# A change to a kernel

A Trainium2 kernel in raw Bass. Each change is traced through the code before it is run; then its result is given, and at the end why.

## The inputs

From the reference program:

~~~python
D_MODEL = 1024
BATCH = 1
SEQ = 256
DEPTH = 2
GRID_W = 64
CTX_LEN = 256
EPS = 1e-6
MLSTM_HEADS = 8
MLSTM_DQK = 64
MLSTM_DV = 64
MLSTM_CONV = 3
MLSTM_CHUNK = 64
DIFF_HEADS = 4
DIFF_DQK = 64
DIFF_DV = 128
ROPE_BASE = 10000.0
Q_BLOCK = 128
CONV_WIDTH = 31
D_FF = 2816
N_EXPERTS = 8
TOP_K = 2
D_FF_EXPERT = 2816
MOE_BLOCK = 128
MQK = MLSTM_HEADS * MLSTM_DQK
MV = MLSTM_HEADS * MLSTM_DV
MG = 4 * MLSTM_HEADS
DQK = DIFF_HEADS * 2 * DIFF_DQK
DVW = DIFF_HEADS * DIFF_DV
OFF_MQ = 0
OFF_MK = OFF_MQ + MQK
OFF_MV = OFF_MK + MQK
OFF_MO = OFF_MV + MV
OFF_MG = OFF_MO + MV
OFF_DQ = OFF_MG + MG
OFF_DK = OFF_DQ + DQK
OFF_DV = OFF_DK + DQK
IN0_WIDTH = OFF_DV + DVW
MIX0_WIDTH = MV + DVW
F32 = jnp.float32
CHUNK = 64
N_MIXERS = 2
MIX_WIDTH = D_MODEL // 2
SGU_CHUNK = 128
SGU_HEADS = 4
SGU_HEAD_DIM = MIX_WIDTH // SGU_HEADS
CONV_WIDTH_2 = 3
N_MEM = 256
XA_HEADS = 4
XA_HEAD_DIM = MIX_WIDTH // XA_HEADS
N_EXPERTS_2 = 16
N_GROUPS = 4
GROUP_SIZE = N_EXPERTS_2 // N_GROUPS
def setup_inputs(seed=0):
    out = dict(first_inputs(seed))
    for name, value in second_inputs(seed + 1).items():
        if name != "x":
            out[name + "_2"] = value
    return out
def setup_inputs(seed=0):
    import zlib
    import numpy as np
    out = dict(_drawn_inputs(seed))
    spreads = {}
    factors = {'sgu_ln_g_2': 5.386, 'sgu_ln_b_2': 15.381, 'sgu_b_2': 8.0}
    for name, (base, spread) in spreads.items():
        noise = np.random.default_rng([zlib.crc32(name.encode()), seed]).standard_normal(out[name].shape)
        drawn = base * np.exp(spread * noise) if base else spread * noise
        out[name] = jnp.asarray(drawn.astype(out[name].dtype))
    for name, factor in factors.items():
        out[name] = (out[name] * factor).astype(out[name].dtype)
    return out
~~~

## The kernel

This version passes the check below. Parts that the changes do not touch are left out, as marked.

~~~python
from contextlib import ExitStack
import numpy as np
import concourse.bass as bass
from concourse import mybir
P = 128
F32 = mybir.dt.float32
ALU = mybir.AluOpType
ACT = mybir.ActivationFunctionType
AX = mybir.AxisListType
D = 1024
KC = D // P
T = 256
TT = T // P
NCH = 512
# ... lines 15 to 21 left out
GS = NE2 // NG
NSTEP2 = (D // 2) // FSTEP
MH, MD = 8, 64
DH, DQ, DV = 4, 64, 128
XH = 4
TAPS = 31
EPS = 1e-6
LN_EPS = 1e-5
LAM_INIT = 0.8 - 0.6
ALPHA = 4 ** 0.25
GR = 40
# ... lines 33 to 37 left out
class Moe:
# ... lines 39 to 43 left out
        self.before = {}
# ... lines 45 to 52 left out
    def pieces(self, r):
        return [divmod(4 * r + g, 3) for g in range(4)]
    def home(self, i, c):
        return divmod(3 * i + c, 4)
# ... lines 57 to 68 left out
MOES = (MOE1, MOEA, MOEB)
for _name in MOE1.counts():
    for _i, _m in enumerate(MOES):
        _m.before[_name] = sum(o.counts()[_name] for o in MOES[:_i])
# ... lines 73 to 79 stand in the diff
        nonlocal pos
        s = pos % RING
        g_at[name] = (s, filled[s])
        filled[s] += 1
# ... lines 84 to 90 left out
    for n in GAP3 + ["pa0", "pg0", "pa1", "pg1"] + LATE + MEMORY + GAP4 + ["pw2_0", "kv1_1", "pw2_1"] + GAP5:
# ... lines 92 to 94 left out
        put(n)
    blocks_follow()
    for n in ["zb0", "zb1", "zb2", "zb3", "woB0", "woB1"]:
        put(n)
# ... lines 99 to 113 stand in the diff
    return FILL[NFILL * i // SLOTS:NFILL * (i + 1) // SLOTS] if 0 <= i < SLOTS else []
def lagged(chunks):
    out = []
    for i, f in enumerate(chunks):
        out += [f] + ([f"{chunks[i - 1]}T"] if i else [])
    return out + [f"{chunks[-1]}T"]
def plan_banks():
    names = [f"mod0_{c}" for c in range(4)] + [f"mod0_{c}T" for c in range(4)]
    names += ["dq0", "dq1", "dk0", "dk1", "dkc0", "dkc1", "dv0", "dv1", "dvc0", "dvc1", "ig", "fg"]
    names += ["mk0", "mk1", "mkc0", "mkc1", "mq0", "mq1"]
# ... lines 124 to 130 stand in the diff
    names += ["kv0k0", "kv0k1", "kv0v0", "kv0v1", "kv1k0", "kv1k1"]
    names += lagged(GAP4) + ["kv1v0"] + [f"pw2{n}{t}" for n in range(2) for t in range(TT)]
    names += lagged(GAP5) + ["kv1v1", "rt1", "pos1"]
    names += [f"za{n}{j}" for n in range(3) for j in range(2)] + ["sguT"]
# ... lines 135 to 139 left out
def two_blocks(nc, A, out):
    g_at = plan_stream()
    bank_of = plan_banks()
    with ExitStack() as ctx:
# ... lines 144 to 146 left out
        def sem(name):
            if name not in sems:
                sems[name] = ctx.enter_context(nc.semaphore(name))
            return sems[name]
        ring = sb("ring", [P, RING, KC, NCH])
        dreg = sb("dreg", [P, RING * 2 * D])
        arena = sb("arena", [P, 5664])
        X = sb("X", [P, TT, D])
        XN = sb("XN", [P, TT, D])
        TOK = sb("TOK", [P, TT, D])
        wide = sb("wide", [P, 8 * D])
# ... lines 158 to 169 left out
        GP = carve(wide, 0, 2, D)
        T1 = carve(wide, 2 * D, KC, T)
        RS = carve(wide, 4 * D, 4, D)
# ... lines 173 to 180 left out
        sm = sb("sm", [P, 512])
# ... lines 182 to 185 left out
        gates = sb("gates", [P, TT, NE2 + GS])
# ... lines 187 to 197 left out
        dring = carve(dreg, 0, RING, 2, D)
# ... lines 199 to 203 left out
        vaug = carve(arena, 0, 4, MH, MD + 1)
        osig = carve(arena, 2080, TT, NCH)
# ... lines 206 to 208 left out
        RSf = RS[:, :, :].rearrange("p a n -> p (a n)")
# ... lines 210 to 212 left out
        HR = carve(RSf, 1024, MH, 4, MD + 1)
        T2f = T2[:, :, :].rearrange("p k t -> p (k t)")
        SEL = carve(T2f, 0, 2 * MH, P)
        XNf = XN[:, :, :].rearrange("p t n -> p (t n)")
# ... lines 217 to 220 left out
        GCt = sb("GCt", [P, 6, GR])
# ... lines 222 to 233 left out
        XGS = {"1": carve(wide, 2 * D, KC, NE1 * CAP), "A": carve(wide, D, KC, NG * CAP), "B": carve(wide, D, KC, NG * CAP)}
        XG2 = carve(wide, 2 * D, KC, P)
        PMG = arena[:, 4096:4096 + 1536]
        HQ = carve(RB[:, :, :].rearrange("p a n -> p (a n)"), 0, 4, 2, P)
        YS = carve(T2f, 0, D)
        PMS = carve(T2f, D, 2, 2 * P)
        PTM = carve(T2f, D + 4 * P, 4, P)
        PM2 = carve(T2f, D, 2, P)
        PTM2 = carve(T2f, D + 4 * P, 2, P)
# ... lines 243 to 274 left out
        for i, n in enumerate(["mq", "mk", "mv", "mo"]):
            wsrc[n] = chunk(win, i * NCH)
        wsrc["gates"] = chunk(win, 2048, 32)
        for i, n in enumerate(["dq", "dk", "dv"]):
            wsrc[n] = chunk(win, 2080 + i * NCH)
        for c in range(2):
            wsrc[f"wo{c}"] = chunk(A["l0_w_out"], c * NCH)
            wsrc[f"pa{c}"] = chunk(A["l1_conv_pw1_w"], c * NCH)
            wsrc[f"pg{c}"] = chunk(A["l1_conv_pw1_w"], D + c * NCH)
# ... lines 284 to 293 left out
        last_output.update(dq="dq1", dk="dkc1", dv="dvc1", gates="fg", mk="mkc1", mq="mq1", mv="mvc1", mo="mo1")
# ... lines 295 to 299 left out
        def row(v, n):
            return v.rearrange("(a n) -> a n", a=1).broadcast_to([P, n])
# ... lines 302 to 330 left out
        def _(sp):
# ... lines 332 to 353 left out
            def load(name):
                s, n = g_at[name]
                slot_free(s)
                w = 32 if name == "gates" else NCH
                sp.dma_start(ring[:, s, :, 0:w], wsrc[name]).then_inc(sem(f"chunk_in{s}"), 16)
                holder[s] = name
            def dense_loads(w1, w3, w2):
                for st in range(NSTEP):
                    s = st % RING
                    f = slice(st * FSTEP, (st + 1) * FSTEP)
# ... lines 364 to 375 left out
            def expert_loads(m, w1, w3, w2, updated):
                def columns(i):
                    b, q = divmod(i, m.steps)
                    e, st = divmod(q, m.halves)
                    return b * m.experts + e, slice(st * FSTEP, (st + 1) * FSTEP)
# ... lines 381 to 410 left out
            def second_loads(m, w1, w3, w2):
                with sp.If(spilled(sp, m) > 0):
                    with sp.Fori(0, m.bins) as b:
                        for r in range(2):
                            with sp.Fori(0, m.steps // unrolled(m)) as c:
                                for h in range(unrolled(m)):
                                    f = bass.ds(c * FSTEP, FSTEP) if m is MOE1 else slice(h * FSTEP, (h + 1) * FSTEP)
# ... lines 418 to 422 left out
                                    sp.dma_start(dring[:, 0, :, :], w2(b, c)[f, :].rearrange("(j p) n -> p j n", p=P)).then_inc(
                                        sem(f"second_in{m.name}"), 16)
                    sp.wait_ge(sem(f"baton{m.name}"), 1 + 2 * m.bins * baton_bin(m))
            load("mod0_0")
# ... lines 427 to 433 stand in the diff
            for n in GAP3 + ["pa0", "pg0", "pa1", "pg1"] + LATE + MEMORY + GAP4 + ["pw2_0", "kv1_1", "pw2_1"] + GAP5:
                load(n)
            expert_loads(MOE1, lambda e: A["l1_moe_w1"][e], lambda e: A["l1_moe_w3"][e], lambda e: A["l1_moe_w2"][e], 3)
            second_loads(MOE1, lambda b, c: A["l1_moe_w1"][b], lambda b, c: A["l1_moe_w3"][b], lambda b, c: A["l1_moe_w2"][b])
# ... lines 438 to 447 left out
            sp.dma_start(out[0].rearrange("(t p) d -> p t d", p=P), X[:, :, :]).then_inc(sem("stored"), 16)
            sp.wait_ge(sem("stored"), 16)
        @block.gpsimd
        def _(pool):
            cnt = {}
            def step(ins, name="pool_step"):
                cnt[name] = cnt.get(name, 0) + 1
                ins.then_inc(sem(name), 1)
                pool.wait_ge(sem(name), cnt[name])
# ... lines 457 to 475 left out
            pool.dma_start(RS[:, 0, 0:NCH], row(A["l0_mlstm_norm_g"], NCH)).then_inc(sem("consts_in"), 16)
            pool.dma_start(RS[:, 0, NCH:D], row(A["l0_diff_norm_g"], NCH)).then_inc(sem("consts_in"), 16)
# ... lines 478 to 488 left out
            step(pool.memset(vaug[:, :, :, MD:MD + 1], 1.0))
            step(pool.memset(WG[:, 0:1, 0, 39:40], 0.0), "masks_made")
            gated = [0]
            def gate_rows(names):
                for f in names:
                    l, c = int(f[3]), int(f[5:])
                    if c not in (4, 5, 10, 11):
                        continue
                    if gated[0]:
                        pool.wait_ge(sem("rows_used"), gated[0])
                    h = c % 2
                    post = A[f"l{l}_mix_post_g"] if c < 6 else A[f"l{l}_ffn_post_g"]
# ... lines 501 to 507 stand in the diff
                    pool.dma_start(RS[:, s, lo:lo + n], row(a, n)).then_inc(sem("params_in"), 16)
            pool.wait_ge(sem("x_updated"), 1)
            pool.dma_start(TOK[:, :, :], A["mem_2"][0].rearrange("(t p) d -> p t d", p=P)).then_inc(sem("mem_loaded"), 16)
            rows_after(1, [(1, 0, A["l1_conv_ln_g"], D), (2, 0, A["l1_conv_ln_b"], D), (3, 0, A["l1_conv_pw2_b"], D)])
# ... lines 512 to 514 left out
            gate_rows(LATE + GAP5[:1])
            last = int(GAP5[1][5:])
# ... lines 517 to 519 left out
            wait_output(pool, GAP5[-1] + "T")
# ... lines 521 to 530 left out
            rows_after(4, [(0, 0, A["sgu_ln_g_2"][0], NCH), (0, NCH, A["sgu_ln_b_2"][0], NCH),
                           (1, 0, A["ln1_g_2"][0], D), (2, 0, A["ln1_b_2"][0], D), (3, 0, A["ln2_g_2"][0], D)])
            pool.dma_start(sguw, A["sgu_w_2"][0].rearrange("h i j -> i h j")).then_inc(sem("sgu_in"), 16)
            rows_after(5, [(0, 0, A["ln2_b_2"][0], D), (1, 0, A["ln1_g_2"][1], D), (2, 0, A["ln1_b_2"][1], D)])
            pool.wait_ge(sem("x_updated"), 6)
            step(pool.memset(hT2[:, :, 0:2], 0.0), "margins")
            rows_after(6, [(3, 0, A["ln2_g_2"][1], D), (0, 0, A["ln2_b_2"][1], D)])
        @block.tensor
        def _(pe):
# ... lines 540 to 572 left out
            def mod_job(name):
                w = chunk_in(name)
                o = bank_for(name)
                for r in range(2):
                    for g in range(4):
                        m = pe.matmul(o[QUAD * g:QUAD * (g + 1), :], CQ[:, 4 * r + g, :], w[:, 4 * r + g, :],
                                      start=r == 0, stop=r == 1)
                filled(m, name)
            def mod_turn(name):
                c = int(name[5:])
                i = MODS.index(name)
# ... lines 584 to 593 left out
            def mod_jobs(chunks):
                for i, f in enumerate(chunks):
                    mod_job(f)
                    if i:
                        mod_turn(chunks[i - 1])
                mod_turn(chunks[-1])
# ... lines 600 to 628 left out
            for c in range(3):
                mod_job(f"mod0_{c}")
            pe.wait_ge(sem("cols_read"), 1)
            pe.wait_ge(sem("normed"), 1)
            turn_job(XN)
            mod_job("mod0_3")
# ... lines 635 to 637 left out
            turn_job(TOK)
            wait_operand(1)
            w = chunk_in("dq")
            for t in range(TT):
                tok_unit(f"dq{t}", T1, t, w)
            w = chunk_in("dk")
            for t in range(TT):
                tok_unit(f"dk{t}", T1, t, w)
            for j in range(2):
                feat_unit(f"dkc{j}", T2, j, w, fresh=j == 0)
            w = chunk_in("dv")
            for t in range(TT):
                tok_unit(f"dv{t}", T1, t, w)
            for t in range(TT):
                tok_unit(f"dvc{t}", T2, t, w)
            chunk_in("gates")
# ... lines 654 to 660 left out
            w = chunk_in("mk")
            for j in range(2):
                feat_unit(f"mk{j}", T1, j, w)
            for j in range(2):
                feat_unit(f"mkc{j}", T2, j, w)
            w = chunk_in("mq")
            for j in range(2):
                feat_unit(f"mq{j}", T1, j, w)
            w = chunk_in("mv")
            for t in range(TT):
                tok_unit(f"mv{t}", T1, t, w)
            for t in range(TT):
                tok_unit(f"mvc{t}", T2, t, w)
            w = chunk_in("mo")
            for t in range(TT):
                m = tok_unit(f"mo{t}", T1, t, w)
            for i, n in enumerate("qk"):
                pe.wait_ge(sem("rotated"), i + 1)
                for b in range(2):
                    o = bank_for(f"d{n}T{b}")
                    for j in range(2):
                        for t in range(TT):
                            c = 2 * b + j
                            m = pe.transpose(o[:, j * T + t * P:j * T + (t + 1) * P],
                                             XN[:, t, i * NCH + c * P:i * NCH + (c + 1) * P], ident[:, :])
                    filled(m, f"d{n}T{b}")
            pe.wait_ge(sem("gate_rows"), 1)
# ... lines 688 to 694 left out
            def diff_scores(u):
                h, t = divmod(u, TT)
                if u:
                    pe.wait_ge(sem("diff_exp"), 2 * u)
                for i in range(2):
                    r = slice(i * DQ, (i + 1) * DQ)
# ... lines 701 to 709 left out
            def diff_values(u):
                h, t = divmod(u, TT)
# ... lines 712 to 714 left out
                for s in range(4):
                    m = pe.matmul(banks[7][:, 0:DV], PT[:, u % 2, s * P:(s + 1) * P], vd[:, s, h * DV:(h + 1) * DV],
# ... lines 717 to 719 left out
            for u in range(2 * DH):
# ... lines 721 to 725 left out
                for f in fills_at(u):
                    mod_job(f)
                for f in fills_at(u - 2):
# ... lines 729 to 732 left out
            def mlstm_scores(h):
                r = slice((h % 2) * MD, (h % 2) * MD + MD)
# ... lines 735 to 740 left out
                for d in range(2):
                    m = pe.matmul(banks[6][:, d * T:(d + 1) * T], SEL[0:GR, d * MH + h, :], nM, start=True, stop=True)
                m.then_inc(sem("mlstm_scored"), 1)
            def mlstm_values(h):
                if h:
                    pe.wait_ge(sem("mlstm_out"), h)
                parts = ([[(0, 128), (1, 384), (2, 640)], [(0, 0), (1, 256), (2, 512), (3, 768)]],
                         [[(0, 128), (1, 384), (2, 512), (3, 768)], [(0, 0), (1, 256), (3, 640)]])
                for d in range(2):
                    pe.wait_ge(sem("mlstm_weighted"), 2 * h + d + 1)
                    for t in range(TT):
                        ps = parts[d][t]
                        for n, (s, at) in enumerate(ps):
                            lo = (2 * d + t) * (MD + 1)
                            m = pe.matmul(banks[7][:, lo:lo + MD + 1], WDs[h % 2][:, d, at:at + P], vaug[:, s, h, :],
# ... lines 756 to 758 left out
            for h in range(MH):
                if h + 1 < MH:
                    mlstm_scores(h + 1)
                mlstm_values(h)
                for f in fills_at(2 * DH + h):
                    mod_job(f)
                for f in fills_at(2 * DH + h - 2):
                    mod_turn(f)
# ... lines 767 to 774 stand in the diff
                w = chunk_in(f"wo{n}")
                for t in range(TT):
                    tok_unit(f"wo{n}{t}", T1, t, w, fresh=n == t == 0)
            mod_jobs(GAP2)
            pe.wait_ge(sem("normed"), 3)
            turn_job(XN)
            def dense_ffn():
                nu = TT * NSTEP
                for i in range(nu + 2):
                    if i < nu:
                        st, t = divmod(i, TT)
# ... lines 786 to 795 left out
                    if i >= 2:
                        st, t = divmod(i - 2, TT)
# ... lines 798 to 814 left out
            def moe(m, src):
# ... lines 816 to 818 left out
                def gather(n):
                    at, k = divmod(n, KC)
# ... lines 821 to 832 left out
                def slot_gates():
                    for b in range(m.bins):
                        for r in range(3):
                            at = 2 * CAP * b + 32 * r
                            for t in range(TT):
                                i = pe.matmul(banks[2][:, (3 * b + r) * GS:(3 * b + r + 1) * GS],
                                              PMG[:, t * 2 * half + at:t * 2 * half + at + P], gates[:, t, b * GS:(b + 1) * GS],
# ... lines 840 to 866 left out
                def down(i):
                    b, q = divmod(i, m.steps)
# ... lines 869 to 898 left out
                def scatter(b, p, o):
                    t, h = divmod(p, 2)
# ... lines 901 to 1095 left out
            for b in range(2):
                o = bank_for(f"tokT{b}")
                for j in range(2):
                    for t in range(TT):
                        c = 2 * b + j
                        m = pe.transpose(o[:, j * T + t * P:j * T + (t + 1) * P], TOK[:, t, c * P:(c + 1) * P], ident[:, :])
# ... lines 1102 to 1108 left out
            turn_job(X)
# ... lines 1110 to 1112 left out
            moe(MOEA, X)
            pe.wait_ge(sem("x_updated"), 6)
            turn_job(X)
# ... lines 1116 to 1126 left out
            turn_job(X)
# ... lines 1128 to 1131 left out
            moe(MOEB, X)
        @block.scalar
        def _(act):
            cnt = {}
            def step(ins, name="act_step"):
                cnt[name] = cnt.get(name, 0) + 1
                ins.then_inc(sem(name), 1)
                act.wait_ge(sem(name), cnt[name])
# ... lines 1140 to 1145 left out
            def root():
                n = cnt.get("rooted", 0)
                act.wait_ge(sem("variance"), n + 1)
                step(act.activation(sm[:, 16:32], sm[:, 0:16], ACT.Sqrt), "rooted")
# ... lines 1150 to 1169 left out
            for c in range(4):
                if c in (0, 1):
                    root()
# ... lines 1173 to 1177 left out
            def mod_parts(name):
                i = MODS.index(name)
                o = take(name)
                if i >= 2:
                    b, n = bank_of[f"{MODS[i - 2]}T"]
# ... lines 1183 to 1218 left out
            for n, s in (("mv0", 2), ("mv1", 3), ("mvc0", 0), ("mvc1", 1)):
                o = take(n)
                freed(act.activation(vaug[:, s, :, 0:MD], o[:, :].rearrange("p (h d) -> p h d", h=MH), ACT.Copy), n)
            for t in range(TT):
                o = take(f"mo{t}")
                freed(act.activation(osig[:, t, :], o[:, :], ACT.Sigmoid), f"mo{t}")
# ... lines 1225 to 1230 left out
            step(act.activation(gE, gE, ACT.Exp), "gate_rows")
            act.wait_ge(sem("lambdas"), 1)
            step(act.activation(sm[:, 40:42], sm[:, 40:42], ACT.Exp), "lambda_exp")
            for u in range(2 * DH):
# ... lines 1235 to 1246 left out
                for f in fills_at(u - 1):
# ... lines 1248 to 1250 left out
            def mlstm_evict(h):
                act.wait_ge(sem("mlstm_summed"), h + 1)
                step(act.activation(HR[:, h, :, :], banks[7][:, 0:4 * (MD + 1)].rearrange("p (a d) -> p a d", a=4), ACT.Copy),
                     "mlstm_out")
            act.wait_ge(sem("diff_out"), 2 * DH)
            act.wait_ge(sem("gate_cols"), 1)
            for h in range(MH):
# ... lines 1258 to 1262 left out
                for d in range(2):
                    for s in range(2):
                        act.activation(WD[:, d, s * T:(s + 1) * T], banks[6][:, d * T:(d + 1) * T], ACT.Exp,
                                       bias=GCt[:, s, 32 * d + h:32 * d + h + 1])
                    act.activation(WD[:, d, 2 * T:896], AR[:, d, :], ACT.Exp).then_inc(sem("mlstm_exp"), 1)
                if h:
                    mlstm_evict(h - 1)
# ... lines 1270 to 1283 stand in the diff
                    evict_tok("wo", n, t)
            for f in GAP2:
                mod_parts(f)
            root()
            root()
# ... lines 1289 to 1306 left out
            for t in range(TT):
                for n in range(2):
                    act.activation(XN[:, t, n * NCH:(n + 1) * NCH], banks[4 + 2 * t + n][:, :], ACT.Copy).then_inc(
# ... lines 1310 to 1312 left out
            for f in GAP3:
                mod_parts(f)
            def moe(m, scl=None, shf=None):
# ... lines 1316 to 1326 left out
                def gathered(n):
                    at, k = divmod(n, KC)
# ... lines 1329 to 1379 left out
            root()
            root()
            act.wait_ge(sem("conv_gains"), 1)
            operand(T1, SCL[:, 3, :], MODX[:, 1, 0:8])
            def make_diag(n):
                u, tap = divmod(n, TAPS)
# ... lines 1386 to 1405 left out
            for f in LATE:
# ... lines 1407 to 1425 left out
            for b in range(4):
                act.wait_ge(sem("turned"), 4 * turn[0] + b + 1)
                act.activation(XN[:, b % 2, (b // 2) * NCH:(b // 2 + 1) * NCH], banks[4 + b][:, :], ACT.Copy).then_inc(
# ... lines 1429 to 1431 left out
            for f in GAP4:
                mod_parts(f)
            root()
            act.wait_ge(sem("conv_normed"), 1)
            for t in range(TT):
                m = act.activation(XN[:, t, :], XN[:, t, :], ACT.Silu)
# ... lines 1438 to 1441 left out
            for f in GAP5:
                mod_parts(f)
            root()
            root()
# ... lines 1446 to 1448 left out
            for t in range(TT):
                m = act.activation(gates[:, t, 0:NE1], gates[:, t, 0:NE1], ACT.Exp, bias=sm[:, 60 + t:61 + t])
            step(m, "router_act")
            moe(MOE1, SCL[:, 4, :], MODX[:, 1, 24:32])
            root()
# ... lines 1454 to 1511 left out
        def _(dve):
            cnt = {}
            def step(ins, name="dve_step"):
                cnt[name] = cnt.get(name, 0) + 1
                ins.then_inc(sem(name), 1)
                dve.wait_ge(sem(name), cnt[name])
# ... lines 1518 to 1525 left out
            def invert_root():
                n = cnt.get("variance", 0)
                dve.wait_ge(sem("rooted"), n)
                step(dve.reciprocal(sm[:, 64:80], sm[:, 16:32]))
            stats = sm[:, 96:96 + 24].rearrange("p (t c s) -> p t c s", t=2, c=2)
            mv = sm[:, 120:124].rearrange("p (t s) -> p t s", t=2)
# ... lines 1532 to 1546 left out
                step(dve.tensor_scalar(sm[:, 0:2], sm[:, 32:34], EPS, None, ALU.add), "variance")
# ... lines 1548 to 1550 left out
            def layer_norm(src, dst, g, b, eps, width, pieces=True):
# ... lines 1552 to 1560 left out
                step(dve.tensor_scalar(sm[:, 0:2], mv[:, :, 1], eps, None, ALU.add), "variance")
                for t in range(TT):
                    m = dve.scalar_tensor_tensor(src[:, t, :], src[:, t, :], mv[:, t, 0:1], g, ALU.subtract, ALU.mult)
                step(m)
                invert_root()
# ... lines 1566 to 1572 left out
            def post(g, src, pieces=True):
# ... lines 1574 to 1578 left out
                for t in range(TT):
                    m = dve.scalar_tensor_tensor(X[:, t, :], src[:, t, :], sm[:, 64 + t:65 + t], X[:, t, :], ALU.mult, ALU.add)
                step(m, "x_updated")
            dve.memset(gates[:, :, :], 0.0)
# ... lines 1583 to 1588 left out
            step(dve.tensor_copy(CQ[:, :, :], CT[:, :, 0:1].broadcast_to([P, KC, QUAD])))
            step(dve.tensor_copy(CQ[:, :, 1:2], CT[:, :, 1:2]), "c_spread")
            dve.wait_ge(sem("x_loaded"), 16)
            rms(X)
            scale_rows(XN, X)
            dve.wait_ge(sem("ctx_loaded"), 16)
            rms(TOK)
            scale_rows(TOK, TOK)
# ... lines 1597 to 1599 left out
            def mod_job(name):
                l, c = int(name[3]), int(name[5:])
                name = f"{name}T"
                o = take(name)
                if c in (4, 5, 10, 11):
                    rows = RB
                    if name == GAP5[1] + "T":
                        rows = RB2
                        dve.wait_ge(sem("last_rows_in"), 32)
                    else:
                        row_jobs[0] += 1
                        dve.wait_ge(sem("rows_in"), 32 * row_jobs[0])
                    dst = GP[:, int(c > 5), (c % 2) * NCH:(c % 2 + 1) * NCH]
                    free(dve.tensor_tensor(dst, o[:, :], rows[:, 0, :], ALU.add), name)
                    step(dve.tensor_tensor(dst, dst, rows[:, 1, :], ALU.mult), "rows_used")
                    return
                m = MODX[:, l, 4 * c:4 * c + 4]
                free(dve.tensor_reduce(m, quads(o)[:, :, 0, :], axis=AX.X, op=ALU.add), name)
                step(dve.tensor_tensor(m, m, PCOL[:, 0, 64 * l + 4 * c:64 * l + 4 * c + 4], ALU.add))
# ... lines 1619 to 1621 left out
            for c in range(4):
                o = take(f"mod0_{c}T")
                dve.tensor_reduce(MODX[:, 0, 4 * c:4 * c + 4], quads(o)[:, :, 0, :], axis=AX.X, op=ALU.add)
                free(dve.tensor_reduce(MODC[:, 4 * c:4 * c + 4], quads(o)[:, :, 1, :], axis=AX.X, op=ALU.add), f"mod0_{c}T")
# ... lines 1626 to 1630 left out
            for i, n in enumerate("qk"):
                for t in range(TT):
                    o = take(f"d{n}{t}")
                    v = XN[:, t, i * NCH:(i + 1) * NCH]
                    if i == 0 and t == 0:
                        dve.wait_ge(sem("turned"), 4)
                    c = rope[:, t:t + 1, 0, :].broadcast_to([P, 8, 64])
                    dve.tensor_tensor(v.rearrange("p (g d) -> p g d", g=8), o[:, :].rearrange("p (g d) -> p g d", g=8), c, ALU.mult)
                    ov = o[:, :].rearrange("p (g a f d) -> p g a f d", g=8, a=2, f=2)
                    tv = TOK[:, t, i * NCH:(i + 1) * NCH].rearrange("p (g a f d) -> p g a f d", g=8, a=2, f=2)
# ... lines 1641 to 1643 left out
                    for f in range(2):
                        m = dve.tensor_tensor(tv[:, :, :, f, :], ov[:, :, :, 1 - f, :], sv[:, :, :, f, :].broadcast_to([P, 8, 2, 16]), ALU.mult)
                    free(m, f"d{n}{t}")
                    m = dve.tensor_tensor(v, v, TOK[:, t, i * NCH:(i + 1) * NCH], ALU.add)
                step(m, "rotated")
            s = g_at["gates"][0]
            dve.wait_ge(sem("gate_pad"), 1)
            dve.wait_ge(sem("masks_made"), 1)
            dve.wait_ge(sem(f"chunk_in{s}"), 16 * (g_at["gates"][1] + 1))
# ... lines 1653 to 1678 left out
            fw, bw = slice(0, 8), slice(32, 40)
            def scans(dst, src, data0, op0, op1):
                c, s = slice(0, T), slice(T, 2 * T)
# ... lines 1682 to 1699 left out
            for i in range(2):
                m = dve.reduce_sum(sm[:, 40 + i:41 + i], lamv[:, 2 * i, :], axis=AX.X)
# ... lines 1702 to 1704 left out
            step(dve.tensor_scalar(sm[:, 43:44], sm[:, 42:43], LAM_INIT, -1.0, ALU.add, ALU.mult))
            o = take("gT")
            free(dve.tensor_copy(GCt[:, :, :], o[:, 0:6 * GR].rearrange("p (a n) -> p a n", a=6)), "gT")
            wait_output(dve, "mo1")
            for d in range(2):
                m = dve.tensor_copy(SEL[0:GR, d * MH:(d + 1) * MH, :],
                                    ident[0:GR, 32 * d:32 * d + MH].rearrange("p (h a) -> p h a", a=1).broadcast_to([GR, MH, P]))
            step(m)
            step(dve.memset(junk, 0.0), "gate_cols")
            def diff_bias(u):
                c = 2 * (u % 2)
                for i in range(2):
                    dve.wait_ge(sem("diff_scored"), 2 * u + i + 1)
                    m = dve.reduce_max(sm[:, 44 + i:45 + i], banks[4 + i][:, :], axis=AX.X)
                step(m)
                step(dve.tensor_scalar(sm[:, 48 + c:50 + c], sm[:, 44:46], -(DQ ** -0.5), None, ALU.mult), "diff_bias")
            def diff_prob(u):
                c = 2 * (u % 2)
                dve.wait_ge(sem("diff_exp"), 2 * u + 2)
                step(dve.reciprocal(sm[:, 56:58], sm[:, 52 + c:54 + c]))
# ... lines 1725 to 1730 left out
            def diff_out(u):
                h, t = divmod(u, TT)
                dve.wait_ge(sem("diff_summed"), u + 1)
                step(dve.tensor_copy(TOK[:, t, NCH + h * DV:NCH + (h + 1) * DV], banks[7][:, 0:DV]), "diff_out")
            diff_bias(0)
            for u in range(2 * DH):
# ... lines 1737 to 1739 left out
                if u:
                    diff_out(u - 1)
                for f in fills_at(u - 3):
                    mod_job(f)
# ... lines 1744 to 1749 stand in the diff
                    at = 32 * d + h
                    lo = d * T
                    if h:
                        dve.wait_ge(sem("mlstm_exp"), 2 * (h - 1) + d + 1)
                    if d == 0:
                        parts = ((2, slice(0, 256), slice(0, 2), slice(lo, lo + 256)), (3, slice(256, 384), slice(2, 3), slice(lo, lo + 128)))
                    else:
                        parts = ((2, slice(0, 128), slice(0, 1), slice(lo + 128, lo + 256)), (3, slice(128, 384), slice(1, 3), slice(lo, lo + 256)))
                    for s, a, q, b in parts:
                        m = dve.scalar_tensor_tensor(AR[:, d, a], banks[6][:, b], GCt[:, s, at:at + 1],
                                                     msk[:, q, :].rearrange("p a n -> p (a n)"), ALU.add, ALU.min)
                    step(m, "mlstm_args")
                WD = WDs[h % 2]
                for d in range(2):
                    dve.wait_ge(sem("mlstm_exp"), 2 * h + d + 1)
# ... lines 1765 to 1822 stand in the diff
                    dve.wait_ge(sem(f"bank_read{b}"), k + 1)
                    m = piece_stats(XN, t, n)
            step(m)
            post(0, XN, pieces=False)
            rms(X)
            scale_rows(XN, X)
            for f in GAP2:
                mod_job(f)
# ... lines 1831 to 1835 left out
            for t in range(TT):
                for n in range(2):
                    dve.wait_ge(sem("sums_taken"), TT * t + n + 1)
                    m = piece_stats(XN, t, n)
            step(m)
            post(1, XN, pieces=False)
            rms(X)
            scale_rows(XN, X)
            for f in GAP3:
                mod_job(f)
# ... lines 1846 to 1863 left out
            for half in range(2):
                for tap in range(TAPS):
                    for q in range(width):
# ... lines 1867 to 1870 left out
                        if q == 0 and (half, tap) in late_at:
                            mod_job(LATE[late_at.index((half, tap))])
# ... lines 1873 to 1883 left out
            step(layer_norm(XN, XN, RS[:, 1, :], RS[:, 2, :], EPS, D), "conv_normed")
            for f in GAP4:
                mod_job(f)
            step(gains(4, 1, 1, MODX[:, 1, 32:40]))
            for n in range(2):
                for t in range(TT):
                    o = take(f"pw2{n}{t}")
                    free(dve.tensor_tensor(XN[:, t, n * NCH:(n + 1) * NCH], o[:, :], RS[:, 3, n * NCH:(n + 1) * NCH], ALU.add), f"pw2{n}{t}")
                    m = piece_stats(XN, t, n)
            step(m)
            post(0, XN, pieces=False)
            rms(X)
            cnt["normed"] += 1
            scale_rows(XN, X)
            def ranks(dst, v):
                g, n = v.shape[1], v.shape[2]
                a = v.rearrange("p g (a j) -> p g a j", a=1).broadcast_to([P, g, n, n])
                b = v.rearrange("p g (e a) -> p g e a", a=1).broadcast_to([P, g, n, n])
# ... lines 1902 to 1905 left out
                tri = tri8[:, 0:n, 0:n].rearrange("p (a e) j -> p a e j", a=1).broadcast_to([P, g, n, n])
                step(dve.tensor_tensor(s1, s1, tri, ALU.mult))
                step(dve.tensor_tensor(s0, s0, s1, ALU.add))
                step(dve.tensor_reduce(dst, s0, axis=AX.X, op=ALU.add))
            dve.memset(TOK[:, :, :], 0.0)
            for f in GAP5:
                mod_job(f)
            o = take("rt1")
            free(dve.tensor_copy(gates[:, :, 0:NE1], o[:, 0:TT * NE1].rearrange("p (t e) -> p t e", t=TT)), "rt1")
            R1 = sm[:, 208:224].rearrange("p (t e) -> p t e", t=TT)
            ranks(R1, gates[:, :, 0:NE1])
            step(dve.tensor_scalar(sm[:, 208:224], sm[:, 208:224], 2.0, None, ALU.is_lt))
            step(dve.reduce_max(sm[:, 62:64], gates[:, :, 0:NE1], axis=AX.X))
            step(dve.tensor_scalar(sm[:, 60:62], sm[:, 62:64], -1.0, None, ALU.mult), "router_max")
            dve.wait_ge(sem("router_act"), 1)
            step(dve.tensor_tensor(gates[:, :, 0:NE1], gates[:, :, 0:NE1], R1, ALU.mult))
            step(dve.reduce_sum(sm[:, 62:64], gates[:, :, 0:NE1], axis=AX.X))
            step(dve.reciprocal(sm[:, 62:64], sm[:, 62:64]))
            for t in range(TT):
                m = dve.tensor_scalar(gates[:, t, 0:NE1], gates[:, t, 0:NE1], sm[:, 62 + t:63 + t], None, ALU.mult)
            step(m)
            def sort_tokens(m, mask):
# ... lines 1928 to 1933 left out
                step(dve.reduce_max(sm[:, 300:301], o[:, 2 * nb:3 * nb], axis=AX.X))
# ... lines 1935 to 1937 left out
            def moe(m):
# ... lines 1939 to 1942 left out
                for t in range(TT):
                    i = dve.tensor_tensor(PMG[:, t * 2 * half:(t + 1) * 2 * half].rearrange("p (b n) -> p b n", b=m.bins),
                                          wide_chunks.rearrange("p (a n) -> p a n", a=1).broadcast_to([P, m.bins, n]),
                                          place[:, t, 0:m.bins].rearrange("p (b a) -> p b a", a=1).broadcast_to([P, m.bins, n]),
# ... lines 1947 to 1957 left out
                def multiply(r):
# ... lines 1959 to 1963 left out
                    else:
                        b, q = divmod(r, 3 * m.steps // 4)
                        x, q = divmod(q, 3)
# ... lines 1967 to 1969 left out
                def place_slots(b):
                    if b:
                        upto("places_turned", b)
                    for t in range(TT):
                        if m is MOE1:
                            i = dve.tensor_scalar(PMS[:, t, :], homes, place[:, t, b:b + 1], gates[:, t, b:b + 1], ALU.is_equal, ALU.mult)
# ... lines 1976 to 1978 left out
                def add(b, p, o):
                    t, h = divmod(p, 2)
                    v = TOK[:, t, h * NCH:(h + 1) * NCH]
# ... lines 1982 to 1995 left out
                def pick_bin(b, r):
                    dve.memset(junk, 0.0)
                    dve.tensor_scalar(bplace[:, :], place[:, :, bass.ds(b, 1)].rearrange("p t a -> p (t a)"), 0.0, None, ALU.add)
                    return dve.tensor_scalar(bgates[:, :, 0:m.experts], gates[:, :, bass.ds(b * m.experts, m.experts)], 1.0, None, ALU.mult)
# ... lines 2000 to 2119 left out
def rope_table():
    width, axis = 64, 32
# ... lines 2122 to 2124 left out
    inv = (np.float32(10000.0) ** (-np.arange(0, axis, 2, dtype=np.float32) / np.float32(axis))).astype(np.float32)
    parts = []
    for f, sign in ((np.cos, 1), (np.sin, -1)):
        cols = []
# ... lines 2129 to 2131 left out
        parts.append(np.concatenate(cols, axis=1))
    return np.stack(parts, axis=1).astype(np.float32)
# ... lines 2134 to 2147 left out
~~~

## The check

Each version is built for the chip and then run in the instruction-level simulator with its race detector on. The run must end, and the outputs must be finite and agree with the reference within bounds. A version can fail by a data race, a semaphore race, a deadlock, NaN or inf, wrong values, a read of memory that it has not written, or a refusal by the build. The simulator fills memory that was never written with NaN and refuses most reads of bytes that still belong to an earlier tile.

## Change 1, to the kernel above

~~~diff
--- before.py
+++ after.py
@@ -73,7 +73,7 @@
 def plan_stream():
     names = [f"mod0_{c}" for c in range(4)]
     names += ["dq", "dk", "dv", "gates", "mk", "mq", "mv", "mo"]
-    names += FILL + GAP1
+    names += FILL
     names += ["wo0", "wo1"] + GAP2
     g_at, pos, filled = {}, 0, [0] * RING
     def put(name):
@@ -99,15 +99,14 @@
     return g_at
 NDIAG = 16
 TAP_CHUNKS = (3, 7)
-FILL = ["mod0_6", "mod0_7", "mod0_8", "mod0_9", "mod1_3"]
-GAP1 = ["mod0_4", "mod0_5", "mod0_10"]
+FILL = ["mod0_6", "mod0_7", "mod0_8", "mod0_9", "mod1_3", "mod0_4", "mod0_5", "mod0_10"]
 GAP2 = ["mod0_11", "mod1_0"]
 GAP3 = ["mod1_1", "mod1_2"]
 LATE = ["mod1_4", "mod1_5", "mod1_6", "mod1_7"]
 MEMORY = ["kv0_0", "kv0_1", "kv1_0"]
 GAP4 = ["mod1_8", "mod1_9"]
 GAP5 = ["mod1_10", "mod1_11"]
-MODS = FILL + GAP1 + GAP2 + GAP3 + LATE + GAP4 + GAP5
+MODS = FILL + GAP2 + GAP3 + LATE + GAP4 + GAP5
 NFILL = len(FILL)
 SLOTS = 2 * DH + MH
 def fills_at(i):
@@ -124,7 +123,6 @@
     names += ["mv0", "mv1", "mvc0", "mvc1", "mo0", "mo1", "dqT0", "dqT1", "dkT0", "dkT1", "gT"]
     for i in range(SLOTS + 2):
         names += fills_at(i) + [f"{f}T" for f in fills_at(i - 2)]
-    names += lagged(GAP1)
     names += [f"wo{n}{t}" for n in range(2) for t in range(TT)] + lagged(GAP2) + lagged(GAP3)
     names += [f"{w}{c}{j}" for c in range(2) for w in ("pa", "pg") for j in range(2)]
     names += lagged(LATE) + ["taps0", "taps1"]
@@ -427,7 +425,7 @@
             sp.dma_start(X[:, :, :], A["x"][0].rearrange("(t p) d -> p t d", p=P)).then_inc(sem("x_loaded"), 16)
             load("mod0_1")
             sp.dma_start(TOK[:, :, :], A["ctx"][0].rearrange("(t p) d -> p t d", p=P)).then_inc(sem("ctx_loaded"), 16)
-            for n in ["mod0_2", "mod0_3", "dq", "dk", "dv", "gates", "mk", "mq", "mv", "mo"] + FILL + GAP1 + ["wo0", "wo1"] + GAP2:
+            for n in ["mod0_2", "mod0_3", "dq", "dk", "dv", "gates", "mk", "mq", "mv", "mo"] + FILL + ["wo0", "wo1"] + GAP2:
                 load(n)
             sp.wait_ge(sem("x_updated"), 1)
             dense_loads(A["l0_ffn_w1"], A["l0_ffn_w3"], A["l0_ffn_w2"])
@@ -501,7 +499,7 @@
                     pool.dma_start(RB[:, 0, :], row(A[f"l{l}_mod_b"][c * NCH:(c + 1) * NCH], NCH)).then_inc(sem("rows_in"), 16)
                     pool.dma_start(RB[:, 1, :], row(post[h * NCH:(h + 1) * NCH], NCH)).then_inc(sem("rows_in"), 16)
                     gated[0] += 1
-            gate_rows(GAP1 + GAP2)
+            gate_rows(FILL + GAP2)
             def rows_after(v, loads):
                 pool.wait_ge(sem("x_updated"), v)
                 for s, lo, a, n in loads:
@@ -767,8 +765,7 @@
             for i in range(2):
                 for f in fills_at(SLOTS - 2 + i):
                     mod_turn(f)
-            mod_jobs(GAP1)
-            pe.wait_ge(sem("mixed"), 1)
+            pe.wait_ge(sem("mixed"), 2)
             pe.wait_ge(sem("mlstm_out"), MH)
             turn_job(TOK)
             for n in range(2):
@@ -1270,14 +1267,14 @@
                 for f in fills_at(2 * DH + h - 1):
                     mod_parts(f)
             mlstm_evict(MH - 1)
-            for f in fills_at(SLOTS - 1) + GAP1:
+            for f in fills_at(SLOTS - 1):
                 mod_parts(f)
+            act.wait_ge(sem("mix_variance"), 1)
+            step(act.activation(sm[:, 184:208], sm[:, 160:184], ACT.Sqrt), "mix_rooted")
             def evict_tok(name, n, t):
                 o = take(f"{name}{n}{t}")
                 act.activation(XN[:, t, n * NCH:(n + 1) * NCH], o[:, :], ACT.Copy).then_inc(
                     sem(f"bank_read{bank_of[f'{name}{n}{t}'][0]}"), 1)
-            root()
-            root()
             operand(T1)
             for n in range(2):
                 for t in range(TT):
@@ -1744,6 +1741,29 @@
             diff_out(2 * DH - 1)
             dve.wait_ge(sem(f"bank_read{bank_of['mo1'][0]}"), bank_of["mo1"][1] + 1)
             step(dve.memset(junk, 0.0), "mlstm_operands")
+            DN = sm[:, 128:128 + 32].rearrange("p (a h) -> p a h", a=4)
+            hs = sm[:, 160:184].rearrange("p (t n) -> p t n", t=TT)
+            def diff_gains(t):
+                v = TOK[:, t, NCH:D]
+                step(dve.tensor_tensor(XN[:, t, NCH:D], v, v, ALU.mult))
+                step(dve.tensor_reduce(hs[:, t, MH:MH + 4], XN[:, t, NCH:D].rearrange("p (h d) -> p h d", h=4), axis=AX.X, op=ALU.add))
+                dve.tensor_scalar(hs[:, t, MH:MH + 4], hs[:, t, MH:MH + 4], 1.0 / DV, EPS, ALU.mult, ALU.add)
+                dve.scalar_tensor_tensor(v, v, 1.0 - LAM_INIT, RS[:, 0, NCH:D], ALU.mult, ALU.mult)
+                step(dve.tensor_tensor(osig[:, t, :], osig[:, t, :], RS[:, 0, 0:NCH], ALU.mult))
+            def normalise(h):
+                dve.wait_ge(sem("mlstm_out"), h + 1)
+                dn, den, cols = DN[:, :, h], HR[:, h, :, MD], slice(h * MD, (h + 1) * MD)
+                step(dve.scalar_tensor_tensor(dn, den, -1.0, den, ALU.mult, ALU.max))
+                for d in range(2):
+                    m = dve.tensor_tensor(DN[:, 2 * d:2 * d + 2, h], DN[:, 2 * d:2 * d + 2, h], GCt[:, 4:6, 32 * d + h], ALU.max)
+                step(m)
+                step(dve.reciprocal(dn, dn))
+                v = HR[:, h, :, 0:MD]
+                step(dve.tensor_tensor(v, v, dn.rearrange("p (a d) -> p a d", d=1).broadcast_to([P, 4, MD]), ALU.mult))
+                step(dve.tensor_tensor(TOK[:, :, cols], HR[:, h, 0:2, 0:MD], HR[:, h, 2:4, 0:MD], ALU.add))
+                step(dve.tensor_tensor(XN[:, :, cols], TOK[:, :, cols], TOK[:, :, cols], ALU.mult))
+                dve.tensor_reduce(hs[:, :, h:h + 1], XN[:, :, cols], axis=AX.X, op=ALU.add)
+                step(dve.tensor_tensor(TOK[:, :, cols], TOK[:, :, cols], osig[:, :, cols], ALU.mult))
             for h in range(MH):
                 dve.wait_ge(sem("mlstm_scored"), h + 1)
                 for d, msk in enumerate((mskf, mskb)):
@@ -1765,58 +1785,28 @@
                     dve.scalar_tensor_tensor(WD[:, d, 0:512], banks[4][:, :], MD ** -0.5, WD[:, d, 0:512], ALU.mult, ALU.mult)
                     step(dve.scalar_tensor_tensor(WD[:, d, 512:896], banks[5][:, d * P:d * P + 384], MD ** -0.5, WD[:, d, 512:896],
                                                   ALU.mult, ALU.mult), "mlstm_weighted")
+                if h < TT:
+                    diff_gains(h)
+                if h >= 2:
+                    normalise(h - 2)
                 for f in fills_at(2 * DH + h - 3):
                     mod_job(f)
             for i in range(3):
                 for f in fills_at(SLOTS - 3 + i):
                     mod_job(f)
             step(gains(2, 0, 1, MODX[:, 0, 32:40]))
-            dve.wait_ge(sem("mlstm_out"), MH)
-            DN = sm[:, 128:128 + 32].rearrange("p (a h) -> p a h", a=4)
-            for a in range(4):
-                m = dve.scalar_tensor_tensor(DN[:, a, :], HR[:, :, a, MD], -1.0, HR[:, :, a, MD], ALU.mult, ALU.max)
-            step(m)
-            for a in range(4):
-                d, t = divmod(a, TT)
-                m = dve.tensor_tensor(DN[:, a, :], DN[:, a, :], GCt[:, 4 + t, 32 * d:32 * d + MH], ALU.max)
-            step(m)
-            step(dve.reciprocal(sm[:, 128:160], sm[:, 128:160]))
-            for a in range(4):
-                m = dve.tensor_tensor(HR[:, :, a, 0:MD], HR[:, :, a, 0:MD],
-                                      DN[:, a, :].rearrange("p (h a) -> p h a", a=1).broadcast_to([P, MH, MD]), ALU.mult)
-            step(m)
+            normalise(MH - 2)
+            normalise(MH - 1)
+            step(dve.tensor_scalar(hs[:, :, 0:MH], hs[:, :, 0:MH], 1.0 / MD, EPS, ALU.mult, ALU.add), "mix_variance")
+            dve.wait_ge(sem("mix_rooted"), 1)
+            step(dve.reciprocal(sm[:, 184:208], sm[:, 184:208]))
+            inv = sm[:, 184:208].rearrange("p (t n) -> p t n", t=TT)
             for t in range(TT):
-                m = dve.tensor_tensor(TOK[:, t, 0:NCH].rearrange("p (h d) -> p h d", h=MH), HR[:, :, t, 0:MD], HR[:, :, 2 + t, 0:MD], ALU.add)
-            step(m)
-            for t in range(TT):
-                m = dve.tensor_tensor(XN[:, t, :], TOK[:, t, :], TOK[:, t, :], ALU.mult)
-            step(m)
-            hs = sm[:, 160:184].rearrange("p (t n) -> p t n", t=TT)
-            for t in range(TT):
-                dve.tensor_reduce(hs[:, t, 0:8], XN[:, t, 0:NCH].rearrange("p (h d) -> p h d", h=8), axis=AX.X, op=ALU.add)
-                m = dve.tensor_reduce(hs[:, t, 8:12], XN[:, t, NCH:D].rearrange("p (h d) -> p h d", h=4), axis=AX.X, op=ALU.add)
-            step(m)
-            step(dve.tensor_scalar(sm[:, 0:16].rearrange("p (t n) -> p t n", t=TT), hs[:, :, 0:8], 1.0 / MD, EPS, ALU.mult, ALU.add))
-            step(dve.tensor_scalar(sm[:, 184:192].rearrange("p (t n) -> p t n", t=TT), hs[:, :, 8:12], 1.0 / DV, EPS, ALU.mult, ALU.add), "variance")
-            invert_root()
-            step(dve.tensor_copy(sm[:, 192:208], sm[:, 64:80]))
-            step(dve.tensor_copy(sm[:, 0:8], sm[:, 184:192]), "variance")
-            invert_root()
-            for t in range(TT):
-                a = sm[:, 192 + 8 * t:200 + 8 * t].rearrange("p (h a) -> p h a", a=1).broadcast_to([P, 8, MD])
-                b = sm[:, 64 + 4 * t:68 + 4 * t].rearrange("p (h a) -> p h a", a=1).broadcast_to([P, 4, DV])
-                dve.tensor_tensor(TOK[:, t, 0:NCH].rearrange("p (h d) -> p h d", h=8), TOK[:, t, 0:NCH].rearrange("p (h d) -> p h d", h=8), a, ALU.mult)
-                m = dve.tensor_tensor(TOK[:, t, NCH:D].rearrange("p (h d) -> p h d", h=4), TOK[:, t, NCH:D].rearrange("p (h d) -> p h d", h=4), b, ALU.mult)
-            step(m)
-            for t in range(TT):
-                m = dve.tensor_tensor(TOK[:, t, :], TOK[:, t, :], RS[:, 0, :], ALU.mult)
-            step(m)
-            for t in range(TT):
-                dve.tensor_tensor(TOK[:, t, 0:NCH], TOK[:, t, 0:NCH], osig[:, t, :], ALU.mult)
-                m = dve.tensor_scalar(TOK[:, t, NCH:D], TOK[:, t, NCH:D], 1.0 - LAM_INIT, None, ALU.mult)
-            step(m, "mixed")
-            for f in GAP1:
-                mod_job(f)
+                for v, n, w in ((TOK[:, t, 0:NCH], MH, MD), (TOK[:, t, NCH:D], 4, DV)):
+                    r = inv[:, t, 0:MH] if n == MH else inv[:, t, MH:MH + 4]
+                    v = v.rearrange("p (h d) -> p h d", h=n)
+                    m = dve.tensor_tensor(v, v, r.rearrange("p (h a) -> p h a", a=1).broadcast_to([P, n, w]), ALU.mult)
+                step(m, "mixed")
             for n in range(2):
                 for t in range(TT):
                     b, k = bank_of[f"wo{n}{t}"]
~~~

### Trace

1. Hunks in order.
- `plan_stream`: `FILL + GAP1` becomes `FILL`.
- Constants: `FILL` grows from 5 to 8 names, taking in mod0_4, mod0_5 and mod0_10. `MODS` loses `GAP1`, and `NFILL` becomes 8.
- `plan_banks`: `lagged(GAP1)` goes.
- SP load list: `GAP1` goes.
- Pool: `gate_rows(FILL + GAP2)`, which touches RB, `rows_in` and `rows_used`.
- PE: `mod_jobs(GAP1)` goes, and the `mixed` wait rises from 1 to 2.
- ACT: `GAP1` parts and two `root()` calls go. A Sqrt of sm 160:184 into 184:208 arrives, with `mix_variance` and `mix_rooted`.
- DVE: `diff_gains` and `normalise` enter the mLSTM loop and touch TOK, XN, HR, osig, hs and DN. The old mixing block and the `GAP1` jobs go.

2. Stream order. The old order was 6, 7, 8, 9, mod1_3, then 4, 5, 10. The new `FILL` has the same eight names in that order, and then wo0. So `g_at` and the load sequence are unchanged. PE consumes in that order too. The ring has no new cycle.

3. Slots. `FILL[8*i//24:8*(i+1)//24]` gives one name at i = 2, 5, 8, 11, 14, 17, 20 and 23. PE does job i at slot i and its turn two slots later. ACT does parts one slot later, and DVE three later.
- First: mod0_6 is at PE slot 2, ACT 3, turn 4, DVE 5.
- Middle: mod0_4 is at slot 17 (h = 1), ACT at h = 2, turn at h = 3, DVE at h = 4.
- Last: mod0_10 is at slot 23, ACT after the loop via `fills_at(SLOTS - 1)`, turn via `fills_at(SLOTS - 2 + i)` with i = 1, DVE via `fills_at(SLOTS - 3 + i)` with i = 2.

`plan_banks` runs i to 25, so mod0_10T is named at 25. Chunk and turn alternate, 16 entries. The old list had 10 plus 6, so the count before wo is equal and the names agree with the engines' order.

4. Does Pool feed the right rows? `gate_rows` skips any c outside (4, 5, 10, 11). Over `FILL + GAP2` it serves mod0_4, 5, 10, 11, the order before. DVE waits `32 * row_jobs[0]`, that is 32, 64, 96, 128. Pool reuses RB after `rows_used` 1, 2, 3. Its first RB load has no new wait ahead of it, so DVE at h = 4 cannot hang on it.

5. Gate chunks now write GP inside the loop: GP[:, 0, 0:512] at h = 4, GP[:, 0, 512:1024] at h = 7, GP[:, 1, 0:512] after it. GP is wide 0 to 2047. T1 starts at 2048, and RS spans 4096 to 8191. Is T2, which holds `SEL` at this time, the same memory? Its definition is left out. In MOE1, however, `YS` and `PMS` occupy T2f while GP holds the later layer-1 gate, so in the passing code T2 cannot be GP. Other buffers carved from wide in left-out lines are not visible.

6. `mixed`: `step(m, "mixed")` stands inside `for t in range(TT)`, so it increments twice and `pe.wait_ge(sem("mixed"), 2)` is met only after t = 1. `turn_job(TOK)` therefore sees both halves.

7. Square roots. DVE drops two `variance` steps and two `invert_root` calls, and ACT drops two `root()` calls. `invert_root` waits on `cnt["variance"]`, so both counters fall by two together. The two later pairs (after wo and after GAP2) still match `post` plus `rms`. `root` reads sm 0:16 although `rms` writes only 0:2. The same read happens in the first two roots before any mixing, so those bytes must already be initialised there.

8. Are all 24 values of hs written before ACT's Sqrt? `diff_gains(0)` and `diff_gains(1)` write 8:12 of each t. `normalise` h = 0..7 writes column h for both t. The scaling of 0:8 carries `mix_variance`, and 8:12 was scaled in `diff_gains`. DVE completes in order behind stepped waits, so ACT reads finished data. DVE reads 184:208 only after `mix_rooted`.

9. Deadlock through `mlstm_out`? At loop h, `normalise(h - 2)` waits for h - 1. For h = 2 that is 1, given by `mlstm_evict(0)` in ACT's h = 1 trip, which needs PE's values(0), which need `mlstm_weighted` 2 from DVE's h = 0 trip. For h = 7 it waits for 6, evict(5), in ACT's trip 6. The tail's `normalise(6)` and `normalise(7)` need 7 and 8, and `mlstm_evict(MH - 1)` precedes ACT's `mix_variance` wait. ACT's mod0_10 parts also precede that wait, so DVE's last `mod_job` is served first. No cycle.

10. DVE hazards. The Trainium skill's VectorE page says its pipeline flush does not make a same-engine read-after-write safe without a wait.
- `diff_gains`: the square is stepped and so is the reduce. The hs scale, the v gain and the osig gain touch different bytes, and the last is stepped.
- `normalise`: abs, max, reciprocal, multiply, sum and square are each stepped. The unstepped reduce reads XN, while its neighbour writes TOK.
- Final loop: the two multiplies per t are disjoint.

11. Arithmetic. DN index a = 2d + t pairs with GCt 4 + t at 32d + h, as before. HR 0:2 plus 2:4 sums the directions. Squares are taken before the osig and gain products, and osig is scaled at h = 0 and 1, ahead of `normalise(0)` at h = 2. The gain, gate and 1 - LAM_INIT factors commute with the later 1/rms. Values agree.

12. Operand legality. The strided DN and HR columns are plain SBUF views. The reduce output [P, 2, 1] for [P, 2, 64] keeps the reduced axis, as [P, 1] does for the [P, N] reductions in the passing code. All new operands are SBUF and start at partition 0.

13. Early readers. osig: the DVE wait on mo1's `bank_read` stands before the loop, and mo0 was written earlier in the ACT queue. TOK NCH:D: `diff_out(2 * DH - 1)` closes it. RS row 0 lies in wide 4096 to 5119, while HR starts at RSf 1024, so they are disjoint. The `consts_in` wait is left out.

14. XN as scratch during mLSTM. The q and k transposes that read XN finished before the diff scores, so that use closes. But `XNf` is formed and the next four lines are left out. If WDs or nM lay there, `XN[:, t, NCH:D]` at h = 0 would race with them. Nothing printed places them there, so this stays open.

15. Weighing. Printed counts, orders and arithmetic all close. The riskiest new accesses are the earlier XN and GP writes. TOK NCH:D is closed by `diff_out(2 * DH - 1)`, and HR and osig by `dve.wait_ge(sem("mlstm_out"), h + 1)` and the mo1 wait. Hidden aliases would give a data race. The forecast is a pass, with that reservation.

Verdict before the run: it passes the check (chance of passing: 66 in 100).

### Result

The version passed the check. It also gave the right result on a Trainium2 chip.

## Why change 1 passed

A near version deadlocked:

~~~text
DeadlockException: Deadlock detected!
simulate(): machine quiescent with 52 timeline(s) still parked — deadlock:
  core 0 I-114: parked on SemWait { wait: SyncWait { sync_type: semaphore, id: 111, ant_name: Some("x_updated"), wait_mode: sem_ge_imm, wait_value: Some(1), wait_reg: None }, receive_overhead_ns: 0 }
  core 0 I-12106: parked on SemWait { wait: SyncWait { sync_type: semaphore, id: 220, ant_name: Some("variance"), wait_mode: sem_ge_imm, wait_value: Some(3), wait_reg: None }, receive_overhead_ns: 8 }
[cut]
~~~

From that version to this one:

~~~diff
--- before.py
+++ after.py
@@ -1276,6 +1276,4 @@
                 act.activation(XN[:, t, n * NCH:(n + 1) * NCH], o[:, :], ACT.Copy).then_inc(
                     sem(f"bank_read{bank_of[f'{name}{n}{t}'][0]}"), 1)
-            root()
-            root()
             operand(T1)
             for n in range(2):
~~~

The riskiest place is the square-root handshake. `root()` waits on `variance` for ACT's own count plus one, so each call needs one DVE step named "variance". The change moves the mixing norm to its own pair, "mix_variance" and "mix_rooted", and removes two DVE "variance" steps. It holds because ACT's two `root()` calls before `operand(T1)` go as well.

The near version keeps those two calls and differs in nothing else. Its I-12106 is parked on `variance` at 3, likely ACT, since `root()` is the only printed waiter outside DVE's own steps. The two earlier roots used 1 and 2. DVE's third "variance" belongs to the `post(0, XN, pieces=False)` and `rms(X)` that follow the waits for the wo evictions, and ACT evicts wo only after `root()` and `operand(T1)`. So `x_updated` never reaches 1, where I-114 is parked.

In the kernel before the change, the same two `root()` calls were fed by the two steps named "variance" in the old mixing block. The rule comes from the code and agrees with the message: every `root()` needs its own earlier "variance" step.

The trace in hindsight. The forecast was right. Step 7 decided it: two "variance" steps and two `root()` calls go together. Its "two later pairs (after wo and after GAP2)" fits DVE's two `post` and `rms` places, but is loose for ACT: the printed `root()` pair that serves the first of them stands after the GAP2 parts.

Step 3 is false: "slots i = 2, 5, 8, 11, 14, 17, 20 and 23". `SLOTS` is 2 * 4 + 8 = 16, giving i = 1, 3, 5, 7, 9, 11, 13, 15. mod0_10 is at 15, and "i to 25" is 17. Steps 4 and 5 inherit it: mod0_4 reaches DVE at h = 6, not "h = 4"; mod0_5 follows the loop, not "at h = 7". The conclusions survive.

Steps 5, 13 and 14 rested on left-out carves or waits; the clean run settles those doubts for the simulator.

To carry over. When a change moves a computation off a counted semaphore handshake, count the remaining producer steps against the remaining waits on the other engine, since each `root()` left without its "variance" step waits on a later one that may depend on it.
